# Weight streaming: fetching each raw chunk as two half-chunk DMAs, with arrival semaphores and slot-release waits per half

A Trainium2 kernel in raw Bass, reviewed for correctness before it was run.

## The reference

~~~python
import jax, jax.numpy as jnp
from jax import lax
import numpy as np
D_MODEL = 1024
BATCH = 1
SEQ = 256
DEPTH = 2
N_MIXERS = 2
MIX_WIDTH = D_MODEL
MEM_TOKENS = 256
MEM_HEADS = 4
MEM_WIDTH = MIX_WIDTH // 4
MEM_HEAD_DIM = MEM_WIDTH // MEM_HEADS
MAIN_WIDTH = MIX_WIDTH - MEM_WIDTH
ML_HEADS = 4
ML_HEAD_DIM = MAIN_WIDTH // ML_HEADS
ML_CHUNK = 64
CONV_WIDTH = 4
MLA_HEADS = 6
MLA_NOPE = 128
MLA_ROPE = 64
MLA_QK = MLA_NOPE + MLA_ROPE
MLA_V = MAIN_WIDTH // MLA_HEADS
Q_LORA = 384
KV_LORA = 128
ROPE_THETA = 10000.0
Q_BLOCK = 128
D_FF = 3584
N_EXPERTS = 8
TOP_K = 2
EPS = 1e-6
ML_IN = 4 * MAIN_WIDTH + 2 * ML_HEADS + MEM_WIDTH
MLA_IN = Q_LORA + KV_LORA + MLA_ROPE + MEM_WIDTH
kernel_name = "hybrid_mlstm_mla_memory_moe"
def split_cols(t, sizes):
    idx = np.cumsum(sizes)[:-1].tolist()
    return jnp.split(t, idx, axis=-1)
def rms_norm(x, g):
    xf = x.astype(jnp.float32)
    y = xf * lax.rsqrt(jnp.mean(xf * xf, axis=-1, keepdims=True) + EPS)
    return (y * g.astype(jnp.float32)).astype(x.dtype)
def swiglu(x, w_gate, w_up, w_down):
    return (jax.nn.silu(x @ w_gate) * (x @ w_up)) @ w_down
def causal_depthwise_conv(u, w):
    C = u.shape[-1]
    return lax.conv_general_dilated(
        u, w[:, None, :].astype(u.dtype), window_strides=(1,),
        padding=[(w.shape[0] - 1, 0)], dimension_numbers=('NWC', 'WIO', 'NWC'),
        feature_group_count=C)
def rope_tail(t, positions):
    half = MLA_ROPE // 2
    inv_freq = ROPE_THETA ** (-jnp.arange(half, dtype=jnp.float32) / half)
    ang = positions.astype(jnp.float32)[..., None] * inv_freq
    cos = jnp.cos(ang)[:, :, None, :]
    sin = jnp.sin(ang)[:, :, None, :]
    t_pass, t_rot = t[..., :-MLA_ROPE], t[..., -MLA_ROPE:]
    x1 = t_rot[..., :half].astype(jnp.float32)
    x2 = t_rot[..., half:].astype(jnp.float32)
    rot = jnp.concatenate([x1 * cos - x2 * sin, x2 * cos + x1 * sin], axis=-1).astype(t.dtype)
    return jnp.concatenate([t_pass, rot], axis=-1)
def memory_attention(mq, mem_k, mem_v, q_gain, k_gain):
    B, S, _ = mq.shape
    q = rms_norm(mq.reshape(B, S, MEM_HEADS, MEM_HEAD_DIM), q_gain)
    k = rms_norm(mem_k, k_gain)
    s = jnp.einsum('bshd,bmhd->bhsm', q, k).astype(jnp.float32) * MEM_HEAD_DIM ** -0.5
    p = jax.nn.softmax(s, axis=-1).astype(mem_v.dtype)
    return jnp.einsum('bhsm,bmhd->bshd', p, mem_v).reshape(B, S, MEM_WIDTH)
def mlstm_chunkwise(q, k, v, i_pre, log_f):
    B, S, H, Dh = q.shape
    L = ML_CHUNK
    NC = S // L
    f32 = jnp.float32
    def chunks(t):
        t = t.astype(f32).reshape((B, NC, L, H) + t.shape[3:])
        return jnp.moveaxis(t, (1, 3), (0, 2))
    xs = (chunks(q), chunks(k) * Dh ** -0.5, chunks(v), chunks(i_pre), chunks(log_f))
    causal = jnp.tril(jnp.ones((L, L), dtype=bool))
    def step(carry, inp):
        C, n, m = carry
        qc, kc, vc, ig, lf = inp
        b = jnp.cumsum(lf, axis=-1)
        log_d = jnp.where(causal, b[..., :, None] - b[..., None, :] + ig[..., None, :], -jnp.inf)
        inter = b + m[..., None]
        m_row = jnp.maximum(inter, jnp.max(log_d, axis=-1))
        d = jnp.exp(log_d - m_row[..., None])
        s_inter = jnp.exp(inter - m_row)
        qk = jnp.einsum('bhld,bhsd->bhls', qc, kc) * d
        num = jnp.einsum('bhls,bhsd->bhld', qk, vc) + s_inter[..., None] * jnp.einsum('bhvk,bhlk->bhlv', C, qc)
        den = jnp.sum(qk, axis=-1) + s_inter * jnp.einsum('bhk,bhlk->bhl', n, qc)
        h = num / jnp.maximum(jnp.abs(den), jnp.exp(-m_row))[..., None]
        b_last = b[..., -1]
        g = b_last[..., None] - b + ig
        m_new = jnp.maximum(b_last + m, jnp.max(g, axis=-1))
        w = jnp.exp(g - m_new[..., None])
        decay = jnp.exp(b_last + m - m_new)
        C_new = decay[..., None, None] * C + jnp.einsum('bhs,bhsv,bhsk->bhvk', w, vc, kc)
        n_new = decay[..., None] * n + jnp.einsum('bhs,bhsk->bhk', w, kc)
        return (C_new, n_new, m_new), h
    init = (jnp.zeros((B, H, Dh, Dh), f32), jnp.zeros((B, H, Dh), f32), jnp.zeros((B, H), f32))
    _, hs = lax.scan(step, init, xs)
    return jnp.moveaxis(hs, (0, 2), (1, 3)).reshape(B, S, H, Dh).astype(q.dtype)
def causal_block_attention(q, k, v):
    B, S, H, Dq = q.shape
    qh = q.transpose(0, 2, 1, 3)
    kh = k.transpose(0, 2, 1, 3)
    vh = v.transpose(0, 2, 1, 3)
    kpos = jnp.arange(S)
    scale = Dq ** -0.5
    def block(i):
        start = i * Q_BLOCK
        qb = lax.dynamic_slice_in_dim(qh, start, Q_BLOCK, axis=2)
        s = jnp.einsum('bhqd,bhkd->bhqk', qb, kh).astype(jnp.float32) * scale
        qpos = start + jnp.arange(Q_BLOCK)
        s = jnp.where(kpos[None, :] <= qpos[:, None], s, -jnp.inf)
        p = jax.nn.softmax(s, axis=-1).astype(vh.dtype)
        return jnp.einsum('bhqk,bhkd->bqhd', p, vh)
    out = lax.map(block, jnp.arange(S // Q_BLOCK))
    return jnp.moveaxis(out, 0, 1).reshape(B, S, H, v.shape[-1])
def mlstm_layer(xn, mem_k, mem_v, w_in, conv_w, b_i, b_f, h_norm, mq_norm, mk_norm, w_out):
    B, S, _ = xn.shape
    qk, v, o, ig, fg, mq = split_cols(xn @ w_in, [2 * MAIN_WIDTH, MAIN_WIDTH, MAIN_WIDTH, ML_HEADS, ML_HEADS, MEM_WIDTH])
    qk = jax.nn.silu(causal_depthwise_conv(qk, conv_w))
    q, k = jnp.split(qk, 2, axis=-1)
    heads = lambda t: t.reshape(B, S, ML_HEADS, ML_HEAD_DIM)
    i_pre = (ig + b_i).astype(jnp.float32)
    log_f = jax.nn.log_sigmoid((fg + b_f).astype(jnp.float32))
    h_tilde = mlstm_chunkwise(heads(q), heads(k), heads(v), i_pre, log_f)
    h = rms_norm(h_tilde, h_norm) * jax.nn.sigmoid(heads(o))
    y_mem = memory_attention(mq, mem_k, mem_v, mq_norm, mk_norm)
    return jnp.concatenate([h.reshape(B, S, MAIN_WIDTH), y_mem], axis=-1) @ w_out
def mla_layer(xn, positions, mem_k, mem_v, w_in, cq_norm, ckv_norm, w_uq, w_ukv, q_norm, k_norm, mq_norm, mk_norm, w_out):
    B, S, _ = xn.shape
    c_q, c_kv, k_r, mq = split_cols(xn @ w_in, [Q_LORA, KV_LORA, MLA_ROPE, MEM_WIDTH])
    q = (rms_norm(c_q, cq_norm) @ w_uq).reshape(B, S, MLA_HEADS, MLA_QK)
    kv = (rms_norm(c_kv, ckv_norm) @ w_ukv).reshape(B, S, MLA_HEADS, MLA_NOPE + MLA_V)
    k_nope, v = jnp.split(kv, [MLA_NOPE], axis=-1)
    k = jnp.concatenate([k_nope, jnp.broadcast_to(k_r[:, :, None, :], (B, S, MLA_HEADS, MLA_ROPE))], axis=-1)
    q = rope_tail(rms_norm(q, q_norm), positions)
    k = rope_tail(rms_norm(k, k_norm), positions)
    o = causal_block_attention(q, k, v)
    y_mem = memory_attention(mq, mem_k, mem_v, mq_norm, mk_norm)
    return jnp.concatenate([o.reshape(B, S, MAIN_WIDTH), y_mem], axis=-1) @ w_out
def moe_swiglu(xn, w_router, we_gate, we_up, we_down):
    logits = (xn @ w_router).astype(jnp.float32)
    top_v, top_i = lax.top_k(logits, TOP_K)
    top_w = jax.nn.softmax(top_v, axis=-1)
    gates = jnp.sum(jax.nn.one_hot(top_i, N_EXPERTS, dtype=jnp.float32) * top_w[..., None], axis=-2)
    y = jnp.zeros_like(xn)
    for e in range(N_EXPERTS):
        y = y + gates[..., e:e + 1].astype(xn.dtype) * swiglu(xn, we_gate[e], we_up[e], we_down[e])
    return y
def setup_inputs(seed: int = 0) -> dict:
    key = jax.random.key(seed)
    ks = iter(jax.random.split(key, 48))
    f32 = jnp.float32
    nrm = lambda shape, fan_in: jax.random.normal(next(ks), shape, f32) * fan_in ** -0.5
    gain = lambda n: 1.0 + 0.02 * jax.random.normal(next(ks), (n,), f32)
    x = jax.random.normal(next(ks), (BATCH, SEQ, D_MODEL), f32)
    mem = jax.random.normal(next(ks), (BATCH, MEM_TOKENS, D_MODEL), f32)
    offset = jax.random.randint(next(ks), (BATCH, 1), 0, 1024, dtype=jnp.int32)
    positions = offset + jnp.arange(SEQ, dtype=jnp.int32)[None, :]
    return {
        "x": x, "mem": mem, "positions": positions,
        "mem_norm": gain(D_MODEL), "w_mem_kv": nrm((D_MODEL, 2 * MEM_WIDTH), D_MODEL),
        "ln_mix0": gain(D_MODEL), "w_in0": nrm((D_MODEL, ML_IN), D_MODEL),
        "conv_w0": nrm((CONV_WIDTH, 2 * MAIN_WIDTH), CONV_WIDTH),
        "b_i0": 0.1 * jax.random.normal(next(ks), (ML_HEADS,), f32),
        "b_f0": 3.0 + 0.1 * jax.random.normal(next(ks), (ML_HEADS,), f32),
        "h_norm0": gain(ML_HEAD_DIM), "mq_norm0": gain(MEM_HEAD_DIM), "mk_norm0": gain(MEM_HEAD_DIM),
        "w_out0": nrm((MIX_WIDTH, D_MODEL), MIX_WIDTH),
        "ln_ffn0": gain(D_MODEL), "w_gate0": nrm((D_MODEL, D_FF), D_MODEL),
        "w_up0": nrm((D_MODEL, D_FF), D_MODEL), "w_down0": nrm((D_FF, D_MODEL), D_FF),
        "ln_mix1": gain(D_MODEL), "w_in1": nrm((D_MODEL, MLA_IN), D_MODEL),
        "cq_norm1": gain(Q_LORA), "ckv_norm1": gain(KV_LORA),
        "w_uq1": nrm((Q_LORA, MLA_HEADS * MLA_QK), Q_LORA),
        "w_ukv1": nrm((KV_LORA, MLA_HEADS * (MLA_NOPE + MLA_V)), KV_LORA),
        "q_norm1": gain(MLA_QK), "k_norm1": gain(MLA_QK),
        "mq_norm1": gain(MEM_HEAD_DIM), "mk_norm1": gain(MEM_HEAD_DIM),
        "w_out1": nrm((MIX_WIDTH, D_MODEL), MIX_WIDTH),
        "ln_ffn1": gain(D_MODEL), "w_router1": nrm((D_MODEL, N_EXPERTS), D_MODEL),
        "we_gate1": nrm((N_EXPERTS, D_MODEL, D_FF), D_MODEL),
        "we_up1": nrm((N_EXPERTS, D_MODEL, D_FF), D_MODEL),
        "we_down1": nrm((N_EXPERTS, D_FF, D_MODEL), D_FF),
    }
def reference(x, mem, positions, mem_norm, w_mem_kv,
              ln_mix0, w_in0, conv_w0, b_i0, b_f0, h_norm0, mq_norm0, mk_norm0, w_out0,
              ln_ffn0, w_gate0, w_up0, w_down0,
              ln_mix1, w_in1, cq_norm1, ckv_norm1, w_uq1, w_ukv1, q_norm1, k_norm1, mq_norm1, mk_norm1, w_out1,
              ln_ffn1, w_router1, we_gate1, we_up1, we_down1):
    B, M, _ = mem.shape
    mem_k, mem_v = jnp.split(rms_norm(mem, mem_norm) @ w_mem_kv, 2, axis=-1)
    mem_k = mem_k.reshape(B, M, MEM_HEADS, MEM_HEAD_DIM)
    mem_v = mem_v.reshape(B, M, MEM_HEADS, MEM_HEAD_DIM)
    h = x
    for layer in range(DEPTH):
        if layer % N_MIXERS == 0:
            h = h + mlstm_layer(rms_norm(h, ln_mix0), mem_k, mem_v, w_in0, conv_w0, b_i0, b_f0,
                                h_norm0, mq_norm0, mk_norm0, w_out0)
        else:
            h = h + mla_layer(rms_norm(h, ln_mix1), positions, mem_k, mem_v, w_in1, cq_norm1, ckv_norm1,
                              w_uq1, w_ukv1, q_norm1, k_norm1, mq_norm1, mk_norm1, w_out1)
        if layer % 2 == 0:
            h = h + swiglu(rms_norm(h, ln_ffn0), w_gate0, w_up0, w_down0)
        else:
            h = h + moe_swiglu(rms_norm(h, ln_ffn1), w_router1, we_gate1, we_up1, we_down1)
    return h
_drawn_inputs = setup_inputs
def setup_inputs(seed=0):
    import zlib
    import numpy as np
    out = dict(_drawn_inputs(seed))
    spreads = {}
    factors = {'mem_norm': 3.296,
     'b_i0': 64.0,
     'mq_norm0': 8.0,
     'mk_norm0': 4.388,
     'ln_mix1': 3.004,
     'cq_norm1': 4.691,
     'ckv_norm1': 3.122,
     'q_norm1': 2.763,
     'k_norm1': 4.873,
     'mq_norm1': 8.0,
     'mk_norm1': 8.0,
     'ln_ffn1': 4.959}
    for name, (base, spread) in spreads.items():
        noise = np.random.default_rng([zlib.crc32(name.encode()), seed]).standard_normal(out[name].shape)
        drawn = base * np.exp(spread * noise) if base else spread * noise
        out[name] = __import__('jax').numpy.asarray(drawn.astype(out[name].dtype))
    for name, factor in factors.items():
        out[name] = (out[name] * factor).astype(out[name].dtype)
    return out
~~~

## The kernel before

This version passed the check below.

Parts that the change does not touch are left out, as marked.

~~~python
from contextlib import ExitStack
import concourse.bass as bass
from concourse import mybir
F32 = mybir.dt.float32
F32R = mybir.dt.float32r
I32 = mybir.dt.int32
ALU = mybir.AluOpType
ACT = mybir.ActivationFunctionType
AX = mybir.AxisListType.X
P = 128
EPS = 1e-6
ROPE_THETA = 10000.0
NEG = -1e30
TWO_PI = (201 / 32, 2029 / 2**20, 3.0199159819e-07)
INV_2PI = 0.15915494309189535
HALF_PI = 1.5707963267948966
PI_BOUND = 3.1415925
MAGIC = 1.5 * 2**23
RSQRT_BITS = float(0x5F3759DF - 2**31)
ROOT_SCALE = (16.0 / 3.0) ** 2
RAW_SLOTS = 6
SPLIT_SLOTS = 6
CHUNK = 2048
PIECE = CHUNK // 2
# ... lines 25 to 32 left out
):
    _, S, D = x.shape
    TB = S // P
    KD = D // P
    MH = 4
    MEMW = w_mem_kv.shape[1] // 2
    MD = MEMW // MH
    MAIN = D - MEMW
    LH = b_i0.shape[0]
    LD = MAIN // LH
    QKB = 2 * MAIN // P
    QB = 384 // P
    TAPS = conv_w0.shape[0]
    NOPE = 128
    ROPE = MD
    HALF = ROPE // 2
    QKD = q_norm1.shape[0]
    AH = w_uq1.shape[1] // QKD
    VD = MAIN // AH
    QL = w_uq1.shape[0]
    NE = w_router1.shape[1]
    FF = w_gate0.shape[1]
    FC = 512
    NF = FF // FC
    FB = FC // P
    WIDE = (NF - 1) // 2
    WC = 2 * FC
    NU_MAX = 4
    EXTRA_BRANCHES = 3
    UNITS = NE + NU_MAX
    HALF_SLOTS = P // 2
    RANK_OF_UNIT = (0, 4, 1, 5, 2, 6, 3, 7)
    NARROW_UNITS = (1, 3, 5, 7)
    N_NARROW = len(NARROW_UNITS)
    assert (S, D, MD, LD, AH, QL) == (256, 1024, 64, 192, 6, 384) and FF % FC == 0 and NF % 2 == 1
    with ExitStack() as ctx:
        sem_of = {}
        def sem(name):
            if name not in sem_of:
                sem_of[name] = ctx.enter_context(nc.semaphore(name))
            return sem_of[name]
        def sb(name, shape, dt=F32, scope=ctx):
            return scope.enter_context(nc.sbuf_tensor(name, shape, dt))
        B = [ctx.enter_context(nc.psum_tensor(f"bank{i}", [P, 512], F32)) for i in range(8)]
        raw = sb("raw", [P, RAW_SLOTS, CHUNK])
        w_hi = sb("w_hi", [P, SPLIT_SLOTS, PIECE], F32R)
        w_lo = sb("w_lo", [P, SPLIT_SLOTS, PIECE], F32R)
# ... lines 80 to 109 left out
        G_QN, G_KN, G_MQ, G_MK = at, at + 1, (at + 2, at + 3), (at + 4, at + 5)
        G = {name: a for name, (a, _) in rows.items()}
# ... lines 112 to 151 left out
        with part:
# ... lines 153 to 178 left out
            order_i = sb("order_i", [1, NE], I32, scope=part)
            slot = sb("slot", [P, 3], scope=part)
            no_token = sb("no_token", [P, 1], scope=part)
            rows_next = sb("rows_next", [P, 1], I32, scope=part)
            rows_now = sb("rows_now", [P, 1], I32, scope=part)
        x_rows = nc.dram_tensor("x_rows", [S + P, D], F32, kind="Internal").ap()
        h_rows = nc.dram_tensor("h_rows", [S + P, D], F32, kind="Internal").ap()
# ... lines 186 to 195 left out
        chunks = []
        def add_chunk(view_shape, src):
            chunks.append((view_shape, src))
            return len(chunks) - 1
        def k_halves(w, c0, n):
            v = w.rearrange("(j k p) n -> j p k n", j=2, p=P)
            return [add_chunk((KD // 2, n), v[j, :, :, c0:c0 + n]) for j in range(2)]
        C_MEM = k_halves(w_mem_kv, 0, 2 * MEMW)[0]
        C_GM = k_halves(w_in0, 4 * MAIN, 2 * LH + MEMW)[0]
        C_QK = len(chunks)
        for t in range(8):
            k_halves(w_in0, t * 384, 384)
        C_V = C_QK + 8
# ... lines 209 to 211 left out
        C_FFN = len(chunks)
        FFN_CHUNKS = 6 * NF
        C_IN1 = C_FFN + FFN_CHUNKS
        chunks_b = []
        first, chunks = chunks, chunks_b
        k_halves(w_in1, 0, 512)
        k_halves(w_in1, 512, 320)
        C_UKV = C_IN1 + len(chunks)
        for t in range(3):
            add_chunk((2, 256), w_ukv1.rearrange("p (t a n) -> p t a n", t=3, a=2)[:, t])
        C_UQ = C_IN1 + len(chunks)
        for t in range(3):
            add_chunk((QL // P, 384), w_uq1.rearrange("(k p) n -> p k n", p=P)[:, :, 384 * t:384 * t + 384])
        C_OUT1 = C_IN1 + len(chunks)
        for t in range(2):
            k_halves(w_out1, 512 * t, 512)
        C_MOE = C_IN1 + len(chunks)
        sizes = {i: s for i, (s, _) in enumerate(first)} | {C_IN1 + i: s for i, (s, _) in enumerate(chunks)}
        straight = {i: v for i, (_, v) in enumerate(first)} | {C_IN1 + i: v for i, (_, v) in enumerate(chunks)}
        UP, DOWN = (KD // 2, FC), (2, D)
        WROW = (2, WC)
        def view(t, slot, shape):
            k, n = shape
            return t[:, slot, 0:k * n].rearrange("p (k n) -> p k n", k=k)
        def pieces_of(shape):
            k = shape[0]
            return ((0, (k + 1) // 2), ((k + 1) // 2, k // 2))
        def raw_piece(c, shape, half):
            k0, nk = pieces_of(shape)[half]
            return view(raw, c % RAW_SLOTS, shape)[:, k0:k0 + nk, :]
        def split_piece(t, c, shape, half):
            return view(t, (2 * c + half) % SPLIT_SLOTS, (pieces_of(shape)[half][1], shape[1]))
        TERMS = ((0, 0), (0, 1), (1, 0))
        QUARTERS = ((0, 0), (0, 1), (1, 0), (1, 1))
        back_bank = lambda half, t: B[(6, 0)[half] + t]
        scattered_before = lambda u: 32 + 16 * u + 16 * sum(v < u for v in NARROW_UNITS)
        xT = (xT_hi, xT_lo)
        wS = (w_hi, w_lo)
        aT = (aT_hi, aT_lo)
        blocks = lambda t: t[:, :, :].rearrange("p q (r s) -> p (q r) s", r=2)
        eT = (blocks(aT_hi), blocks(aT_lo))
        GATE_BANKS, UP_BANKS = (0, 6), (1, 7)
        WIDE_STEP = 3 * WC // FC * 2
        SMALL = 8 + WIDE_STEP * (WIDE - 1)
        F = lambda ap: ap.bitcast(F32)
        raw_here = [sem(f"raw_here{i}") for i in range(RAW_SLOTS)]
        hi_ready, lo_ready, piece_used = sem("hi_ready"), sem("lo_ready"), sem("piece_used")
        EARLY = ("mem", "mix0")
        N_EARLY = 2 * KD
        N_ROW_DMAS = len(rows) - len(EARLY) + 2 + 4 + 1
        TILE_OUT0, TILE_IN1, TILE_OUT1 = 5, 7, 15
        TILE_UKV, TILE_UQ = TILE_IN1 + 2, TILE_IN1 + 5
        SCORE_BANK, PROB_BANK = (4, 5, 6, 7, 0, 6), (4, 5, 7, 4, 5, 4)
        H12 = TB * AH
        Q0, MQ0, K0, L0 = 0, H12, H12 + TB * MH, 2 * H12 + TB * MH
        three_banks = lambda t, tb: B[(6, 4, 0, 6, 4, 6)[t - TILE_UKV] + tb]
        q2 = [scr[:, 0:4, :].rearrange("p a b -> p (a b)")[:, i * H12 * ROPE:(i + 1) * H12 * ROPE].rearrange(
            "p (t h a d) -> p t h a d", t=TB, h=AH, a=2) for i in range(2)]
        last_pair = scr[:, 4:6, :].rearrange("p a b -> p (a b)")
        q_squares = [None, (last_pair[:, 0:384], last_pair[:, 384:768]),
                     (c1[:, 1, 0:384], flat3(c2[:, :, :])[:, 0:384])]
        k_squares = kT[:, :, :].rearrange("p h s -> p (h s)")
        mq_squares = qT[:, :, :].rearrange("p h s -> p (h s)")[:, 0:TB * MEMW]
        k_r = c2[:, :, 0:ROPE]
        tile_bank = lambda t, tb: B[4 + 2 * (t % 2) + tb]
        h_bank = lambda t, k: B[2 if (t, k // 2) == (0, 1) else 2 * t + k // 4]
        def copied(t):
            return t + 1 if t <= TILE_OUT0 else t
        def shape_of(c):
            return sizes.get(c, UP)
        block = ctx.enter_context(nc.Block())
        @block.sync
        def _(sp):
            for t in range(TB):
                sp.dma_start(mem_rows[t], mem.rearrange("o (b p) d -> p (o b) d", p=P)[:, t, :]).then_inc(
                    sem(f"mem_here{t}"), 16)
            shape0, src0 = sizes[C_MEM], straight[C_MEM]
            for half, there in enumerate((sem("first_half_here"), raw_here[0])):
                k0, nk = pieces_of(shape0)[half]
                sp.dma_start(raw_piece(C_MEM, shape0, half), src0[:, k0:k0 + nk, :]).then_inc(there, 16)
            for t in range(TB):
                sp.dma_start(h[:, t, :], x.rearrange("o (b p) d -> p (o b) d", p=P)[:, t, :]).then_inc(
                    sem(f"x_here{t}"), 16)
            def small_rows():
                n_dma = 0
                sp.wait_ge(sem("pool_step"), 1)
                for name, (a, vec) in rows.items():
                    if name not in EARLY:
                        nk = vec.shape[0] // P
                        sp.dma_start(gain_rows[a:a + nk, :], vec.rearrange("(k p) -> k p", p=P)).then_inc(
                            sem("rows_here"), 16)
                        n_dma += 1
                for g, vec in ((G_QN, q_norm1), (G_KN, k_norm1)):
                    sp.dma_start(gain_rows[g:g + 1, :], vec.rearrange("(o n) -> o n", o=1)[:, 0:NOPE]).then_inc(
                        sem("rows_here"), 16)
                    n_dma += 1
                for g, vec in ((G_MQ[0], mq_norm0), (G_MQ[1], mq_norm1), (G_MK[0], mk_norm0), (G_MK[1], mk_norm1)):
                    sp.dma_start(gain_rows[g:g + 1, :].rearrange("o (r d) -> o r d", r=2),
                                 vec.rearrange("(o r d) -> o r d", o=1, r=1).to_broadcast([1, 2, MD])).then_inc(
                        sem("rows_here"), 16)
                    n_dma += 1
                sp.dma_start(conv_rows[:, :], conv_w0.rearrange("t (b p) -> (t b) p", p=P)).then_inc(sem("rows_here"), 16)
                n_dma += 1
                assert n_dma == N_ROW_DMAS
                sp.dma_start(gate_bias[:, 0:1], b_i0.rearrange("(n o) -> n o", o=1)).then_inc(sem("bias_here"), 16)
                sp.dma_start(gate_bias[:, 1:2], b_f0.rearrange("(n o) -> n o", o=1)).then_inc(sem("bias_here"), 16)
                sp.dma_start(hnorm_bc[:, :], h_norm0.partition_broadcast(P)).then_inc(sem("bias_here"), 16)
            def fetch(c, shape, src, more=0):
                if c >= RAW_SLOTS:
                    sp.wait_ge(lo_ready, 2 * (c - RAW_SLOTS + 1 + more))
                slot = c % RAW_SLOTS
                sp.dma_start(view(raw, slot, shape), src).then_inc(raw_here[slot], 16)
            def swiglu_chunks(c0, gate, up, down, more=0):
                def step(c, f, last=None, more=more):
                    for w in (gate, up):
                        for j in range(2):
                            fetch(c, UP, w(j, f), more)
                            c += 1
                    if last is not None:
                        for j in range(2):
                            fetch(c, DOWN, down(j, last), more)
                            c += 1
                step(c0, 0)
                with sp.Fori(0, NF - 1) as i:
                    step(c0 + 4, i + 1, i, more + 6 * i)
                for j in range(2):
                    fetch(c0 + 40 + j, DOWN, down(j, NF - 1), more)
            for c, src in straight.items():
                if c < C_FFN:
                    if c != C_MEM:
                        fetch(c, sizes[c], src)
                    if c == RAW_SLOTS - 1:
                        small_rows()
                        sp.dma_start(qrope_bc[:, :], q_norm1[NOPE:QKD].partition_broadcast(P)).then_inc(
                            sem("tables_here"), 16)
                        sp.dma_start(krope_bc[:, :], k_norm1[NOPE:QKD].partition_broadcast(P)).then_inc(
                            sem("tables_here"), 16)
                        sp.dma_start(pos_i[:, :], positions.rearrange("o (b p) -> p (o b)", p=P),
                                     allow_slow_non_contiguous=True).then_inc(sem("tables_here"), 16)
                        sp.dma_start(w_router[:, :, :], w_router1.rearrange("(k p) e -> p k e", p=P)).then_inc(
                            sem("tables_here"), 16)
            def cols(w):
                v = w.rearrange("(j k p) n -> j p k n", j=2, p=P)
                return lambda j, f: v[j, :, :, bass.ds(f * FC, FC)]
            down_v = w_down0.rearrange("(f j k p) n -> f j p k n", j=2, k=2, p=P)
            swiglu_chunks(C_FFN, cols(w_gate0), cols(w_up0),
                          lambda j, f: down_v[bass.ds(f, 1), j].rearrange("a p k n -> (a p) k n"))
            for c, src in straight.items():
                if c >= C_IN1:
                    fetch(c, sizes[c], src)
            def expert(e, more, c0=C_MOE):
                gate, up = (w.rearrange("e (j k p) n -> j e p k n", j=4, p=P) for w in (we_gate1, we_up1))
                small = [w.rearrange("e (j k p) n -> j e p k n", j=2, p=P) for w in (we_gate1, we_up1)]
                down = we_down1.rearrange("e (f j k p) n -> j e f p k n", j=2, k=2, p=P)
                here = bass.ds(e, 1)
                def wide(c, n, more):
                    for w in (gate, up):
                        for j in range(4):
                            src = w[j, here, :, :, bass.ds(n * WC, WC)].rearrange("a p k n -> (a p) k n")
                            fetch(c, WROW, src, more)
                            c += 1
                def down_rows(c, f, more):
# ... lines 374 to 382 left out
                for w in small:
                    for j in range(2):
                        src = w[j, here, :, :, (NF - 1) * FC:NF * FC].rearrange("a p k n -> (a p) k n")
                        fetch(c, UP, src, more)
                        c += 1
                for n, f in enumerate((NF - 3, NF - 2, NF - 1)):
                    down_rows(c + 2 * n, f, more)
            expert(0, 0)
# ... lines 391 to 407 left out
            out_v = out.rearrange("o (b p) d -> p (o b) d", p=P)
            for n, (half, t) in enumerate(QUARTERS):
                sp.wait_ge(sem("h_added"), n + 1)
                cols = slice(half * 512, (half + 1) * 512)
# ... lines 412 to 414 left out
        def _(pool):
# ... lines 416 to 440 left out
            for j in range(NU_MAX):
                step(pool.memset(nth[:, j, :], float(j + 1)))
            for u, r in enumerate(RANK_OF_UNIT):
                step(pool.memset(unit_rank[:, u, :], float(r)))
            step(pool.memset(first_key[:, 1:NE], 0.0))
# ... lines 446 to 453 left out
            pool.memset(small[:, 0:2], 0.0).then_inc(sem("consts_ready"), 1)
            def turn_halves(src, dst, t1, t2, c, s):
                a, b = src[:, :, 0:HALF], src[:, :, HALF:ROPE]
                step(pool.tensor_tensor(t1, a, c, ALU.mult))
                step(pool.tensor_tensor(t2, b, s, ALU.mult))
# ... lines 459 to 504 left out
        def _(pe):
            def mm(o, a, b, start, stop, **kw):
                return pe.matmul(o, a, b, start=start, stop=stop, skip_group_check=True, **kw)
            def transpose_rows(src, nk, bank0=0, normed=None, after=None):
                for t in range(TB):
                    if after is not None:
                        pe.wait_ge(sem(after[0]), after[1] + t + 1)
                    if normed is not None:
                        pe.wait_ge(sem("rows_normed"), normed + t + 1)
                    for k in range(0, nk, 2):
                        for kk in (k, k + 1):
                            last = pe.transpose(B[bank0 + k // 2][:, (kk - k) * S + t * P:(kk - k) * S + (t + 1) * P],
                                                src(t, kk), ident[:, :])
                        if t == TB - 1:
                            last.then_inc(sem("xT_psum"), 1)
# ... lines 520 to 523 left out
            def columns(parts, n, bank, ready=None, between=None, rows_first=False, turn_order=(1, 2, 3, 4), inside=None,
                        late=None, behind_first=None):
                seen, total = 0, sum(len(ks) for _, _, ks in parts)
                def product(w, i, k, tb, first, stop):
# ... lines 528 to 530 left out
                    return last
                for j, (c, shape, ks) in enumerate(parts):
                    if j == 1 and between:
                        between()
                    if rows_first and j == len(parts) - 1:
                        pe.wait_ge(lo_ready, 2 * c + 2)
                        for tb in range(TB):
                            for half, (k0, nk) in enumerate(pieces_of(shape)):
                                w = [split_piece(x, c, shape, half) for x in wS]
                                for i, k in enumerate(ks[k0:k0 + nk]):
                                    last = product(w, i, k, tb, False, k == ks[-1])
                                if tb == TB - 1:
                                    last.then_inc(piece_used, 1)
                                    if inside and half == 0:
                                        inside()
                                elif half == 1:
                                    last.then_inc(sem("first_rows"), 1)
                        continue
                    for half, (k0, nk) in enumerate(pieces_of(shape)):
                        if ready is not None:
                            pe.wait_ge(sem("xT_ready"), ready + turn_order[ks[k0] // 2])
                        pe.wait_ge(lo_ready, 2 * c + half + 1)
                        w = [split_piece(x, c, shape, half) for x in wS]
                        for i, k in enumerate(ks[k0:k0 + nk]):
                            for tb in range(TB):
                                last = product(w, i, k, tb, seen == 0, seen == total - 1)
# ... lines 557 to 569 left out
            def ukv(i):
# ... lines 571 to 574 left out
                for half in range(2):
                    pe.wait_ge(lo_ready, 2 * c + half + 1)
                    w = [split_piece(x, c, (2, 256), half) for x in wS]
                    for tb in range(TB):
# ... lines 579 to 606 left out
            pe.wait_ge(sem("xT_ready"), 2)
            columns(full(C_MEM, 512), 512, B[0:2], ready=0, late=x_turned)
            pe.wait_ge(sem("xT_ready"), 6)
            proj(full(C_GM, 264), 264, ready=4)
# ... lines 611 to 634 left out
            def peaks():
                pe.wait_ge(sem("gate_rows_ready"), 1)
                for g, row in enumerate((3, 5)):
                    for t in range(TB):
                        last = pe.transpose(B[5][:, (g * TB + t) * LH:(g * TB + t + 1) * LH],
# ... lines 640 to 645 left out
            for t in range(4):
# ... lines 647 to 650 left out
                for j in range(2):
                    c = C_QK + 2 * t + j
                    for half in range(2):
                        pe.wait_ge(lo_ready, 2 * c + half + 1)
                        w = [split_piece(x, c, (4, 384), half) for x in wS]
                        for q in range(QB):
# ... lines 657 to 771 left out
            def ffn_in(c, which, more, middle=None):
                for j in range(4):
                    if j == 2 and middle:
                        middle()
                    pe.wait_ge(lo_ready, 2 * c + j + 1 + 2 * more)
                    for tb in range(TB):
                        last = ffn_piece(c, j, which, tb)
# ... lines 779 to 787 left out
            def ffn_down(c, more, start, middle=None):
                for j in range(4):
                    if j == 2 and middle:
                        middle()
                    pe.wait_ge(lo_ready, 2 * c + j + 1 + 2 * more)
                    w = [split_piece(x, c + j // 2, DOWN, j % 2) for x in wS]
                    for t in range(TB):
# ... lines 795 to 799 left out
                    last.then_inc(piece_used, 1)
            pe.wait_ge(lo_ready, 2 * C_FFN + 4)
            for tb in range(TB):
                for j in range(4):
# ... lines 804 to 832 left out
            c = C_FFN + 40
            pe.wait_ge(lo_ready, 2 * c + 4)
            for t in range(TB):
                pe.wait_ge(sem("aT_last"), t + 1)
# ... lines 837 to 863 left out
            for t in range(3):
                uq(t)
            def heads_turned(src, b, dst):
                for hd in (2 * b, 2 * b + 1):
                    for t in range(TB):
                        last = pe.transpose(dst[:, (hd % 2) * S + t * P:(hd % 2) * S + (t + 1) * P],
                                            src[:, t, hd, 0:NOPE], ident[:, :])
                last.then_inc(sem("headsT_psum"), 1)
            def pair_turned(src, j, dst):
                for t in range(TB):
                    last = pe.transpose(dst[:, t * P:(t + 1) * P],
                                        src[:, t, 2 * j:2 * j + 2, :].rearrange("p h d -> p (h d)"), ident[:, :])
                return last
            pe.wait_ge(sem("qmT_copied"), 1)
# ... lines 878 to 1009 left out
            def e_in(c, which, more):
                for j in range(4):
                    pe.wait_ge(lo_ready, 2 * c + j + 1 + 2 * more)
                    w = [split_piece(x, c + j // 2, UP, j % 2) for x in wS]
                    for i in range(2):
# ... lines 1015 to 1019 left out
            def e_in_wide(c, banks, more, gathered=None, inside=None):
                for k in range(KD):
                    if gathered is not None and k % 4 == 0:
                        pe.wait_ge(sem("gather_ready"), gathered + k // 4 + 1)
                    pe.wait_ge(lo_ready, 2 * c + k + 1 + 2 * more)
                    w = [split_piece(x, c + k // 2, WROW, k % 2) for x in wS]
                    for half in range(2):
# ... lines 1027 to 1048 left out
            def e_down_end(c, more, u, by_columns, narrow):
# ... lines 1050 to 1056 left out
                def ready(j):
                    if j % 2 == 0:
                        pe.wait_ge(sem("eaT_half"), 2 * u + j // 2 + 1)
                    pe.wait_ge(lo_ready, 2 * c + j + 1 + 2 * more)
                if by_columns:
                    for half in range(2):
# ... lines 1063 to 1076 left out
            def e_down(c, more, t, start, narrow, inside=None):
                terms = down_terms(narrow)
                for j in range(2 * FB):
                    if inside and j == FB:
                        inside()
                    if j % FB == 0:
                        pe.wait_ge(sem("eaT_ready"), t + j // FB + 1)
                    pe.wait_ge(lo_ready, 2 * c + j + 1 + 2 * more)
                    w = [split_piece(x, c + j // 2, DOWN, j % 2) for x in wS]
                    for half in range(2):
# ... lines 1087 to 1090 left out
            def back(v):
                pe.wait_ge(sem("onehotT_ready"), v + 1)
                for half, t in QUARTERS:
                    if t == 0:
                        pe.wait_ge(sem("ys_ready"), 2 * v + half + 1)
                    for n, ys in enumerate((ys_hi, ys_lo)):
                        last = mm(back_bank(half, t)[:, :], onehotT[:, t * P:(t + 1) * P],
                                  ys[:, half * 512:(half + 1) * 512], n == 0, n == 1)
# ... lines 1099 to 1123 left out
                e_turn(n, t, 0)
                e_in(c + 2, 1, more)
                e_turn(n + 1, t + 1, 1)
                def next_turned():
                    e_turn_halves(n0 + NF - 1)
                    if not last:
                        gathered_turned(u + 1)
                e_down(c + 4, more, t, False, narrow, inside=next_turned)
                e_down_end(c + 8, more, u, last, narrow)
                if last:
                    back(u - (NE - 1))
                    return
                e_in_wide(C_MOE + FFN_CHUNKS, GATE_BANKS, more, gathered=2 * u + 2)
                pe.wait_ge(sem("y_scaled"), 2 * u + 2)
            keep_busy(6, 6)
            start_unit(0, first=True)
            for u in range(NE - 1):
                unit(u, narrow=u in NARROW_UNITS)
            unit(NE - 1, narrow=NE - 1 in NARROW_UNITS, last=True)
            pe.wait_ge(sem("units_known"), 1)
            def extra_unit(j):
                n_over = pe.value_load(unit_i[0:1, NU_MAX:NU_MAX + 1], min_val=0, max_val=NU_MAX)
                with pe.If(n_over > j):
                    run_extra(j)
                    if j + 1 < EXTRA_BRANCHES:
                        extra_unit(j + 1)
                    else:
                        run_extra(NU_MAX - 1)
            def run_extra(j):
                pe.wait_ge(sem("rows_kept"), TB)
                pe.wait_ge(sem("h_added"), 4 * (j + 1))
                start_unit(NE + j)
                unit(NE + j, last=True)
            extra_unit(0)
        @block.scalar
        def _(act):
            steps = [0]
            def step(ins):
                steps[0] += 1
                ins.then_inc(sem("act_step"), 1)
            def settle():
                act.wait_ge(sem("act_step"), steps[0])
            done = [0]
            def split_high(p, shape, more=0, lap=0):
                c, half = p // 2, p % 2
                if p == 2 * C_MEM:
                    act.wait_ge(sem("first_half_here"), 16)
                elif half == 0 or p == 2 * C_MEM + 1:
                    act.wait_ge(raw_here[c % RAW_SLOTS], 16 * (c // RAW_SLOTS + 1) + 16 * lap)
                if p >= SPLIT_SLOTS:
                    act.wait_ge(piece_used, p - SPLIT_SLOTS + 1 + 2 * more)
                act.activation(split_piece(w_hi, c, shape, half), raw_piece(c, shape, half), ACT.Copy).then_inc(hi_ready, 1)
            def splits_to(p):
                while done[0] <= p:
                    split_high(done[0], shape_of(done[0] // 2))
                    done[0] += 1
            def sumsq(rows_t, col, junk):
                return act.activation(junk, rows_t, ACT.Square, accum_out=stat[:, 0, col:col + 1])
            def norm_rows(halves_there):
                name, counts = halves_there
                for half in range(2):
                    for t in range(TB):
                        if half == 0:
                            act.wait_ge(sem(name), counts[t])
                        else:
                            rows_added[0] += 1
                            act.wait_ge(sem("rows_added"), rows_added[0])
                        r = slice(half * 512, (half + 1) * 512)
                        sumsq(h[:, t, r], 2 * t + half, xr[:, t, r]).then_inc(sem("sumsq_ready"), 1)
            rows_added = [0]
            def high_T(nk, base, gain, bank0=0, after=None, k0=0):
                for b in range(nk // 2):
                    act.wait_ge(sem("xT_psum"), base + b + 1)
                    if after is not None:
                        act.wait_ge(piece_used, after + b + 1)
                    for kk in range(2):
                        k = 2 * b + kk
                        ins = act.activation(xT_hi[:, k0 + k, :], B[bank0 + b][:, kk * S:(kk + 1) * S], ACT.Copy,
                                             scale=1.0 if gain is None else gains[:, gain + k:gain + k + 1])
                    ins.then_inc(sem("xT_hi_ready"), 1)
            def whole(c):
                act.wait_ge(piece_used, 2 * c)
            act.wait_ge(sem("pool_step"), 1)
            for name in EARLY:
                a, vec = rows[name]
                act.dma_start(gain_rows[a:a + KD, :], vec.rearrange("(k p) -> k p", p=P)).then_inc(
                    sem("early_rows_here"), 16)
            act.wait_ge(sem("ident_ready"), 1)
            act.activation(small[:, 63:64], iota[:, 0:1], ACT.Square)
            def mem_sumsq(t):
                act.wait_ge(sem(f"mem_here{t}"), 16)
                sumsq(mem_rows[t], t, flat3(qkT[:, :, :])[:, t * D:(t + 1) * D]).then_inc(sem("sumsq_ready"), 1)
            mem_sumsq(0)
            act.wait_ge(sem("gains_psum"), 1)
            act.activation(gains[:, 0:N_EARLY], B[4][:, 0:N_EARLY], ACT.Copy).then_inc(sem("gains_ready"), 1)
            act.wait_ge(sem("gains_ready"), 1)
            high_T(4, 0, G["mem"])
            splits_to(2 * C_MEM + 1)
            high_T(4, 2, G["mem"] + 4, bank0=2, k0=4)
            for t in range(TB):
                act.wait_ge(sem(f"x_here{t}"), 16)
                sumsq(h[:, t, :], TB + t, xr[:, t, :]).then_inc(sem("sumsq_ready"), 1)
            splits_to(2 * C_MEM + 2)
            mem_sumsq(1)
            splits_to(2 * C_GM + 1)
            high_T(KD, 4, G["mix0"], bank0=4, after=0)
            splits_to(2 * C_GM + 3)
            whole(C_MEM + 2)
            act.wait_ge(sem("rows_normed"), TB)
            for t in range(TB):
# ... lines 1234 to 1356 left out
            def silu_gate(c, more, n):
                act.wait_ge(piece_used, 2 * (c + more))
                if not isinstance(n, int) or n > 0:
                    act.wait_ge(sem("act_done"), n)
                for tb in range(TB):
# ... lines 1362 to 1405 left out
            act.wait_ge(sem("tile_evacuated"), copied(TILE_IN1))
            for n, cols in enumerate((slice(0, QL), slice(QL, QL + P))):
                for tb in range(TB):
                    act.activation(scr[:, 2 * n + tb, 0:cols.stop - cols.start], c1[:, tb, cols],
# ... lines 1410 to 1422 left out
            def ukv_out(i):
                whole(C_UKV + i + 1)
                for part_i, dst in ((0, kS), (1, vS)):
                    for tb in range(TB):
                        src = three_banks(TILE_UKV + i, tb)[:, :].rearrange("p (h d) -> p h d", h=2)
                        ins = act.activation(dst[:, tb, 2 * i:2 * i + 2, :], src[:, :, part_i * NOPE:(part_i + 1) * NOPE],
                                             ACT.Copy, scale=stat[:, 4, L0 + 2 + tb:L0 + 3 + tb])
                    ins.then_inc(sem("keys_copied" if part_i == 0 else "tile_evacuated"), 1)
# ... lines 1431 to 1437 left out
            def q_squared(i):
# ... lines 1439 to 1447 left out
                ins.then_inc(sem("q_squared"), 1)
            def turned(dst, src, n, **kw):
                act.wait_ge(sem("headsT_psum"), n)
                act.activation(dst, src, ACT.Copy, **kw).then_inc(sem("headsT_ready"), 1)
            two = lambda ap: ap.rearrange("p h s -> p (h s)")
            ukv_out(0)
# ... lines 1454 to 1508 left out
            splits_to(2 * C_OUT1 + 1)
            high_T(2, 23, None, bank0=1, k0=6)
            probs_turned(5)
            high_T(2, 24, None, bank0=3, k0=2)
            splits_to(2 * C_OUT1 + 2)
            splits_to(2 * C_OUT1 + 4)
            high_T(2, 25, None, bank0=0, k0=4)
            splits_to(2 * (C_MOE + 1) + 1)
            act.wait_ge(sem("tile_evacuated"), copied(TILE_OUT1))
# ... lines 1518 to 1550 left out
            def keep_gate(u):
                act.wait_ge(sem("slots_known"), u + 1)
                act.activation(gslot[:, :], slot[:, 0:2], ACT.Copy).then_inc(sem("turned"), 1)
            def unit(u, narrow=False, last=False):
                more, lap, n0, t0 = FFN_CHUNKS * u, NF * u, NF * u, (NF - 1) * u
                p0 = 2 * C_MOE
                def pieces(a, b, m=more, lp=lap):
                    for j in range(a, b):
                        split_high(p0 + j, WROW, m, lp)
# ... lines 1560 to 1627 left out
        def _(dve):
# ... lines 1629 to 1638 left out
            def split_low(p, shape, more=0):
                c, half = p // 2, p % 2
                dve.wait_ge(hi_ready, p + 1 + 2 * more)
                dve.tensor_tensor(split_piece(w_lo, c, shape, half), raw_piece(c, shape, half),
                                  F(split_piece(w_hi, c, shape, half)), ALU.subtract).then_inc(lo_ready, 1)
            def splits_to(p):
                while done[0] <= p:
# ... lines 1646 to 1661 left out
            def norm_rows():
# ... lines 1663 to 1667 left out
                for t in range(TB):
                    dve.tensor_scalar(xr[:, t, :], h[:, t, :], stat[:, 4, t:t + 1], None, ALU.mult).then_inc(
                        sem("rows_normed"), 1)
            def low_T(nk, base, gain, bank0=0, k0=0):
                for b in range(nk // 2):
                    dve.wait_ge(sem("xT_hi_ready"), base + b + 1)
# ... lines 1674 to 1699 left out
            dve.wait_ge(sem("mem_copied"), 1)
            def head_sums(src, dst, scratch):
                chain(dve.tensor_tensor(scratch, src, src, ALU.mult))
                chain(dve.tensor_reduce(dst, scratch, AX, ALU.add))
# ... lines 1704 to 2230 left out
            def slots(u):
                dve.wait_ge(sem("turn_psum"), u + 1)
                dve.tensor_copy(slot[:, :], B[3][:, S:S + 3]).then_inc(sem("slot_copied"), 1)
                dve.wait_ge(sem("slot_copied"), u + 1)
                token = slot[:, 2:3]
# ... lines 2236 to 2358 left out
_INS = [
# ... lines 2360 to 2365 left out
def kernel(**inputs):
# ... lines 2367 to 2372 left out
    for name in _INS:
        a = _np.ascontiguousarray(inputs[name])
        arrays[f"in_{name}_dram"] = a
        args.append(nc.dram_tensor(f"in_{name}_dram", a.shape, _mybir.dt.from_np(a.dtype), kind="ExternalInput").ap())
    shape = tuple(inputs["x"].shape)
    args.append(nc.dram_tensor("out_0_dram", shape, _mybir.dt.float32, kind="ExternalOutput").ap())
# ... lines 2379 to 2382 left out
~~~

## The change

Weights stream through six raw SBUF slots, are split by ScalarE and VectorE into high and low parts, and then feed the matmuls. The change fetches every chunk as two DMAs, one per piece, and gives each half of each slot its own arrival semaphore, so ScalarE can begin on the first piece before the second has landed. The refill of a half waits only until the low split of the matching half of the slot's previous chunk is done, so the next transfer starts one piece earlier. The special case for the first chunk, with its own `first_half_here` semaphore, folds into the general rule.

~~~diff
--- before.py
+++ after.py
@@ -253,9 +253,9 @@
         GATE_BANKS, UP_BANKS = (0, 6), (1, 7)
         WIDE_STEP = 3 * WC // FC * 2
         SMALL = 8 + WIDE_STEP * (WIDE - 1)
         F = lambda ap: ap.bitcast(F32)
-        raw_here = [sem(f"raw_here{i}") for i in range(RAW_SLOTS)]
+        raw_here = [sem(f"raw_here{i}") for i in range(2 * RAW_SLOTS)]
         hi_ready, lo_ready, piece_used = sem("hi_ready"), sem("lo_ready"), sem("piece_used")
         EARLY = ("mem", "mix0")
         N_EARLY = 2 * KD
         N_ROW_DMAS = len(rows) - len(EARLY) + 2 + 4 + 1
@@ -285,11 +285,11 @@
             for t in range(TB):
                 sp.dma_start(mem_rows[t], mem.rearrange("o (b p) d -> p (o b) d", p=P)[:, t, :]).then_inc(
                     sem(f"mem_here{t}"), 16)
             shape0, src0 = sizes[C_MEM], straight[C_MEM]
-            for half, there in enumerate((sem("first_half_here"), raw_here[0])):
+            for half in range(2):
                 k0, nk = pieces_of(shape0)[half]
-                sp.dma_start(raw_piece(C_MEM, shape0, half), src0[:, k0:k0 + nk, :]).then_inc(there, 16)
+                sp.dma_start(raw_piece(C_MEM, shape0, half), src0[:, k0:k0 + nk, :]).then_inc(raw_here[half], 16)
             for t in range(TB):
                 sp.dma_start(h[:, t, :], x.rearrange("o (b p) d -> p (o b) d", p=P)[:, t, :]).then_inc(
                     sem(f"x_here{t}"), 16)
             def small_rows():
@@ -316,12 +316,13 @@
                 sp.dma_start(gate_bias[:, 0:1], b_i0.rearrange("(n o) -> n o", o=1)).then_inc(sem("bias_here"), 16)
                 sp.dma_start(gate_bias[:, 1:2], b_f0.rearrange("(n o) -> n o", o=1)).then_inc(sem("bias_here"), 16)
                 sp.dma_start(hnorm_bc[:, :], h_norm0.partition_broadcast(P)).then_inc(sem("bias_here"), 16)
             def fetch(c, shape, src, more=0):
-                if c >= RAW_SLOTS:
-                    sp.wait_ge(lo_ready, 2 * (c - RAW_SLOTS + 1 + more))
-                slot = c % RAW_SLOTS
-                sp.dma_start(view(raw, slot, shape), src).then_inc(raw_here[slot], 16)
+                for half, (k0, nk) in enumerate(pieces_of(shape)):
+                    if c >= RAW_SLOTS:
+                        sp.wait_ge(lo_ready, 2 * (c - RAW_SLOTS + more) + half + 1)
+                    sp.dma_start(raw_piece(c, shape, half), src[:, k0:k0 + nk, :]).then_inc(
+                        raw_here[2 * (c % RAW_SLOTS) + half], 16)
             def swiglu_chunks(c0, gate, up, down, more=0):
                 def step(c, f, last=None, more=more):
                     for w in (gate, up):
                         for j in range(2):
@@ -1165,12 +1166,9 @@
                 act.wait_ge(sem("act_step"), steps[0])
             done = [0]
             def split_high(p, shape, more=0, lap=0):
                 c, half = p // 2, p % 2
-                if p == 2 * C_MEM:
-                    act.wait_ge(sem("first_half_here"), 16)
-                elif half == 0 or p == 2 * C_MEM + 1:
-                    act.wait_ge(raw_here[c % RAW_SLOTS], 16 * (c // RAW_SLOTS + 1) + 16 * lap)
+                act.wait_ge(raw_here[2 * (c % RAW_SLOTS) + half], 16 * (c // RAW_SLOTS + 1) + 16 * lap)
                 if p >= SPLIT_SLOTS:
                     act.wait_ge(piece_used, p - SPLIT_SLOTS + 1 + 2 * more)
                 act.activation(split_piece(w_hi, c, shape, half), raw_piece(c, shape, half), ACT.Copy).then_inc(hi_ready, 1)
             def splits_to(p):
~~~

## The check

The check is the build for the chip, then a run in the instruction-level simulator with its race detector on. The run must end, and the outputs must be finite and agree with the reference within bounds. The ways it can end:

A. it passes
B. a data race: two accesses to the same memory (SBUF, PSUM or DRAM) that nothing orders, a PSUM bank conflict among them
C. a semaphore race: a wait that different increments can meet, or an increment or clear that is not ordered with a wait and can change what the wait sees
D. deadlock or hang: instructions wait on each other for ever, whether the build finds the cycle, the simulator stops, or the run times out
E. NaN or inf turns up in an output or on the way
F. wrong values: finite, but they differ from the reference by more than the check allows
G. a read of memory that was never written or still holds another tile's data, or an access out of bounds
H. the build refuses the kernel: no space, an operand or instruction that the hardware rules do not allow, or a check of the builder such as low-precision accumulation
I. the chip stops the program with an error

## The review, before the run

**Arrival semaphores.** `fetch` increments `raw_here[2 * (c % RAW_SLOTS) + half]` by 16. `split_high` waits on the same index for `16 * (c // RAW_SLOTS + 1) + 16 * lap`. Each semaphore gets one increment per lap. Chunk 0 is issued by hand on `raw_here[0]` and `raw_here[1]`, which are its two indices. A MoE unit has 42 chunks, which is 7 laps of 6 and equals `NF`, so `lap = NF * u` still holds. One semaphore never has two DMAs in flight, because the refill waits for the split of that half. Safe.

**Release counts.** `lo_ready` rises by one per piece, in order, from VectorE alone. Piece `2*(c-6)+half` is finished at the value `2*(c-6)+half+1`, and the new wait asks for exactly that. In the loops, `more + 6 * i` adds 12 per trip, which matches six chunks of two pieces. Safe as a count.

**Deadlock.** Each refill waits for no more than before. Two transfers in SP program order replace one, and no cycle appears. In the lines shown, nothing still waits on `first_half_here`.

**Shapes and operands.** `src[:, k0:k0+nk, :]` and `raw_piece` have equal shapes for (4,n), (2,n) and (3,384). The last splits into two rows and one. Slicing a dynamic source after `rearrange` should keep its offset. Five more semaphores are unlikely to be too many.

**Raw slot reuse (least trust).** The new wait assumes that half 0 of a chunk lies over half 0 of the slot's previous chunk. The layout does not give that. `view` packs from the slot's start, `t[:, slot, 0:k * n]`, so the border between the halves sits at `k0 * n` and moves with the chunk's shape. The old wait required both pieces of the old chunk, so the moving border did not matter.

- Chunks 0 and 1 are (4,512), with the border at column 1024. Chunks 6 and 7 are (4,384): half 0 covers 0..767, inside the old half 0. Half 1 covers 768..1535 and waits for both old pieces. Safe, because the chunk shrinks.
- Chunks 2 and 3 are the gate and memory projection, (4,264). Their half 0 is 0..527 and half 1 is 528..1055. Chunk 8 is (4,384) and uses slot 2 after chunk 2. Its half 0 writes 0..767.
- The wait for chunk 8 half 0 is `2 * (8 - 6) + 0 + 1 = 5`. That proves only that piece 4, chunk 2 half 0, has been split.
- Piece 5 is still to be read at 528..1055, by ScalarE's `activation(..., ACT.Copy)` and by VectorE's `tensor_tensor(..., ALU.subtract)`. VectorE's piece 4 needed only `hi_ready` 5, so ScalarE's piece 5 is not ordered before the DMA either.
- Columns 528..767 are therefore written by the new DMA with nothing ordering it after those two reads. Even the earlier DMA that fills chunk 2 half 1 is unordered with this write, since only piece 5's split waits for it.

No other wait on SP helps: `small_rows` waits only for `pool_step`. Chunk 9 over chunk 3 repeats the pattern.

It recurs wherever a slot's chunk grows: 384-column chunks followed by 512-column ones before the FFN; (2,256) chunk 70 by (4,512) chunk 76; and (3,384) chunk 74, whose second piece is 768..1151, by full-width MoE chunk 80. Inside the FFN and MoE streams both UP and DOWN have their border at 1024, so the steady loops are clean. The fault is at the seams.

**Numerics and first failure.** The arithmetic is unchanged. Values could go wrong if the DMA wins, but the race detector should object at the chunk 8 refill, long before any output is compared.

**Split buffers.** `w_hi` and `w_lo` reuse is still guarded by `piece_used`, untouched.

Chances: A 5%, B 86%, C 2%, D 2%, E 0.5%, F 2%, G 1%, H 1%, I 0.5%.
Forecast: B.

## The result

The version failed with a data race.

~~~text
RaceCondition: Single-core race (core 0)
WRITE(raw) without proper synchronization with prior op READ(raw) which is DVE instruction #25, but this WRITE is only synchronized with DVE instructions through #24. The current op is SDMA packets on HWDGE queue of SP (qSPDynamicHW) engines 0,1,2,3,4,5,6,7,8,9,10,11,12,13,14,15 (#39 on engine 0).
Prior Instruction I-19857 : DVE TensorTensor wait:S[hi_ready]>=6 out=[dt.float32r@w_lo_set+5120:[[6144, 128], [1, 528]]] in=[dt.float32@raw_set+4624:[[12288, 128], [1, 528]], dt.float32@w_hi_set+5120:[[6144, 128], [1, 528]]] op=AluOpType.subtract  update:S[lo_ready]++1
Current Instruction I-97 :  SP DMACopy wait:S[lo_ready]>=5 out=[dt.float32@raw_set+4096:[[12288, 128], [384, 2], [1, 384]]] in=[dt.float32@in_w_in0_dram_set+768:[[3336, 128], [427008, 2], [1, 384]]] queue=qSPDynamicHW mode=Copy oob_is_err=True cce_op=AluOpType.bypass single_packet=False ant_dge_precooked=True  update:S[raw_here4]+=16
~~~

## The repair

A later version passed the same check. Against the failing version:

~~~diff
--- before.py
+++ after.py
@@ -231,20 +231,20 @@
         UP, DOWN = (KD // 2, FC), (2, D)
         WROW = (2, WC)
         def view(t, slot, shape):
             k, n = shape
             return t[:, slot, 0:k * n].rearrange("p (k n) -> p k n", k=k)
         def pieces_of(shape):
             k = shape[0]
             return ((0, (k + 1) // 2), ((k + 1) // 2, k // 2))
         def raw_piece(c, shape, half):
-            k0, nk = pieces_of(shape)[half]
-            return view(raw, c % RAW_SLOTS, shape)[:, k0:k0 + nk, :]
+            nk = pieces_of(shape)[half][1]
+            return raw[:, c % RAW_SLOTS, half * PIECE:half * PIECE + nk * shape[1]].rearrange("p (k n) -> p k n", k=nk)
         def split_piece(t, c, shape, half):
             return view(t, (2 * c + half) % SPLIT_SLOTS, (pieces_of(shape)[half][1], shape[1]))
         TERMS = ((0, 0), (0, 1), (1, 0))
         QUARTERS = ((0, 0), (0, 1), (1, 0), (1, 1))
         back_bank = lambda half, t: B[(6, 0)[half] + t]
         scattered_before = lambda u: 32 + 16 * u + 16 * sum(v < u for v in NARROW_UNITS)
         xT = (xT_hi, xT_lo)
         wS = (w_hi, w_lo)
         aT = (aT_hi, aT_lo)
~~~

## Why

The fault lies in two lines that do not agree on what a "half" is. The new `fetch` waits with

`sp.wait_ge(lo_ready, 2 * (c - RAW_SLOTS + more) + half + 1)`

Of the slot's previous chunk, the wait for half 0 proves only that piece 0 has been split. The address comes from `raw_piece`, which sliced `view(raw, c % RAW_SLOTS, shape)`. That view packs the chunk from the start of the slot, so the border between the halves falls at `k0 * n` and depends on the chunk's shape. The old wait, `2 * (c - RAW_SLOTS + 1 + more)`, required both pieces of the old chunk, so the moving border did no harm.

The message fits chunk 8 following chunk 2 in slot 2:

- `C_MEM` and `C_GM` take chunks 0 to 3, so the 384-column chunks start at 4. The source offset 768 is column 768, the third pair, which is chunk 8. The update `raw_here4` is index 2 * (8 % 6) + 0.
- The DMA writes from 4096, which is 2 * 2048, in two runs of 384, so it covers 4096 to 4863.
- Its wait is `lo_ready` >= 5, from 2 * (8 - 6) + 0 + 1. That is the low split of piece 4, chunk 2 half 0.
- The prior read starts at 4624 = 4096 + 528 and is 528 long. It waits for `hi_ready` >= 6, so it is piece 5, chunk 2 half 1, whose shape is (4, 264).
- The two share 4624 to 4863, columns 528 to 767 of the slot.

The read is DVE instruction #25 and the wait reaches only through #24, as the tool says. In this run the read came before the write, but nothing forces that order. ScalarE's high split of piece 5 reads the same columns and is equally uncovered: piece 4's low split had waited only for `hi_ready` 5.

The repair changes only `raw_piece`. A half now starts at `half * PIECE`, a fixed 1024 columns into the slot, with `nk * shape[1]` elements. No piece shown exceeds 1024 elements: (4, 512) has pieces of 2 * 512, (2, 1024) of 1 * 1024, (3, 384) of at most 2 * 384, and the rest are smaller. So half 0 always stays in columns 0 to 1023 and half 1 in 1024 to 2047.

Of the old chunk's bytes, the refill of a half can therefore touch only those of the same half. The chain for those bytes is complete. The `lo_ready` count shows that VectorE's read of them has finished. VectorE had waited on `hi_ready`, so ScalarE's read has finished. ScalarE had waited on `raw_here`, so the earlier DMA has landed.

`fetch`, the hand-written load of chunk 0, `split_high` and `split_low` all take their addresses from `raw_piece`, so writer and readers move together.

This is a cure, not a silencing: the wait stays as early as before, and the overlap is gone. For UP, DOWN and WROW chunks the addresses do not change, because their border was already at 1024. The repair has no unrelated lines.

The tool stopped at one pair. Other seams where the border moves up follow from the same arithmetic, for example (2, 256) followed by (4, 512), but no run reported them. Restoring a wait for both old pieces would also close the race at the cost of the earlier refill (not run).

## On a chip

It could do harm on a chip: if the refill lands before the splits of chunk 2's second half, columns 528 to 767 already hold weights from other columns of `w_in0`, and the gate and memory projection comes out wrong. This rests on the code's waits and on the Trainium skill's page "Trainium Architecture — The Big Picture", which says that engines synchronise only through semaphores. No chip run is shown, and in the simulated order the reported read came first.

## The review in hindsight

The review chose the right letter and named the very pair that the tool reported. The deciding step was to stop treating the release count as the whole question: "Safe as a count" was followed by a test of whether half 0 of the new chunk lies over half 0 of the old one.

It read the packing from `t[:, slot, 0:k * n]`, put numbers on the border for the first pairs of shapes, and cleared chunks 6 and 7 before reaching chunk 8. The wait value 5, the overlap 528 to 767 and the uncovered piece 5 all match the message.

It also saw that UP and DOWN keep the border at 1024, which is the property the repair gives to every chunk. The further seams it listed are consistent with the arithmetic but were not run. One slip: it placed the seams wherever a chunk grows, and so did not list the (3, 384) chunks that follow (4, 320) ones. Those have fewer elements, but their border moves from 640 to 768, so half 0 also runs into the old half 1.

## What to carry to other kernels

When a wait on a whole buffer is split into waits on its parts, check that each part stays inside the same region of the buffer in successive uses, not just that the counts match. A border computed from the shape can move when tiles of different shapes share a slot. Compare the address range of the new write with every old part whose release the wait does not prove, especially where the border moves up, which can happen even when the new tile is smaller in all. Here, pinning each part to a fixed offset, with room for the largest part, kept the early release and removed the overlap.
